# A change to a kernel

A Trainium2 kernel in raw Bass. Each change is traced through the code before it is run; then its result is given, and at the end why.

## The inputs

From the reference program:

~~~python
D_MODEL = 1024
BATCH = 1
SEQ = 128
DEPTH = 1
DEC_BATCH = 1
DEC_SEQ = 512
PAST_LEN = 128
GRID_W = 64
CHUNK = GRID_W
N_HEADS = 4
HEAD_DIM = 256
D_MLSTM = N_HEADS * HEAD_DIM
N_FGROUPS = 4
FGROUP_DIM = 128
D_FOURIER = N_FGROUPS * FGROUP_DIM
N_EXPERTS = 16
N_EGROUPS = 4
EXPERTS_PER_GROUP = N_EXPERTS // N_EGROUPS
TOP_K = 2
D_EXPERT = 512
ALPHA = (2 * DEPTH) ** 0.25
BETA = (8 * DEPTH) ** -0.25
LN_EPS = 1e-6
SPLIT_POINTS = (D_MLSTM, 2 * D_MLSTM, 3 * D_MLSTM, 4 * D_MLSTM, 4 * D_MLSTM + D_FOURIER,
                4 * D_MLSTM + D_FOURIER + D_MODEL, 4 * D_MLSTM + D_FOURIER + 2 * D_MODEL)
GATE_OFFSET = 4 * D_MLSTM + D_FOURIER + 2 * D_MODEL
N_IN = GATE_OFFSET + 4 * N_HEADS
kernel_name = "mlstm_fnet_gated_moe_diffusion_step"
_drawn_inputs = setup_inputs
def setup_inputs(seed: int = 0) -> dict:
    key = jax.random.key(seed)
    ks = jax.random.split(key, 26)
    nrm = lambda k, shape, s: jax.random.normal(k, shape, jnp.float32) * s
    b_in = nrm(ks[8], (DEPTH, N_IN), 0.02)
    f_bias = jax.random.uniform(ks[9], (DEPTH, 2 * N_HEADS), jnp.float32, 3.0, 6.0)
    b_in = b_in.at[:, GATE_OFFSET + 2 * N_HEADS:].add(f_bias)
    return {
        "x_prompt": nrm(ks[0], (BATCH, SEQ, D_MODEL), 1.0),
        "x_sample": nrm(ks[1], (DEC_BATCH, DEC_SEQ, D_MODEL), 1.0),
        "state_C": nrm(ks[2], (DEC_BATCH, DEPTH, 2, N_HEADS, HEAD_DIM, HEAD_DIM), 0.1),
        "state_n": nrm(ks[3], (DEC_BATCH, DEPTH, 2, N_HEADS, HEAD_DIM), 0.1),
        "state_m": nrm(ks[4], (DEC_BATCH, DEPTH, 2, N_HEADS), 1.0),
        "c": nrm(ks[5], (DEC_BATCH, D_MODEL), 1.0),
        "c_ctx": nrm(ks[6], (D_MODEL,), 1.0),
        "w_in": nrm(ks[7], (DEPTH, D_MODEL, N_IN), D_MODEL ** -0.5),
        "b_in": b_in,
        "w_a": nrm(ks[10], (DEPTH, D_MLSTM, D_MODEL), D_MLSTM ** -0.5),
        "w_b": nrm(ks[11], (DEPTH, D_FOURIER, D_MODEL), D_FOURIER ** -0.5),
        "w_out": nrm(ks[12], (DEPTH, D_MODEL, D_MODEL), BETA * D_MODEL ** -0.5),
        "g_head": 1.0 + nrm(ks[13], (DEPTH, D_MLSTM), 0.02),
        "ln1_g": 1.0 + nrm(ks[14], (DEPTH, D_MODEL), 0.02),
        "ln1_b": nrm(ks[15], (DEPTH, D_MODEL), 0.02),
        "ln2_g": 1.0 + nrm(ks[16], (DEPTH, D_MODEL), 0.02),
        "ln2_b": nrm(ks[17], (DEPTH, D_MODEL), 0.02),
        "w_ada": nrm(ks[18], (DEPTH, D_MODEL, 6 * D_MODEL), 0.5 * D_MODEL ** -0.5),
        "b_ada": nrm(ks[19], (DEPTH, 6 * D_MODEL), 0.02),
        "w_router": nrm(ks[20], (D_MODEL, N_EXPERTS), D_MODEL ** -0.5),
        "b_router": nrm(ks[21], (N_EXPERTS,), 0.01),
        "w_gate": nrm(ks[22], (DEPTH, N_EXPERTS, D_MODEL, D_EXPERT), D_MODEL ** -0.5),
        "w_up": nrm(ks[23], (DEPTH, N_EXPERTS, D_MODEL, D_EXPERT), D_MODEL ** -0.5),
        "w_down": nrm(ks[24], (DEPTH, N_EXPERTS, D_EXPERT, D_MODEL), BETA * D_EXPERT ** -0.5),
    }
def setup_inputs(seed=0):
    import zlib
    import numpy as np
    out = dict(_drawn_inputs(seed))
    spreads = {}
    factors = {'state_C': 8.0,
     'state_n': 8.0,
     'state_m': 8.0,
     'g_head': 46.721,
     'ln2_g': 23.254,
     'ln2_b': 23.386,
     'b_router': 19.143}
    for name, (base, spread) in spreads.items():
        noise = np.random.default_rng([zlib.crc32(name.encode()), seed]).standard_normal(out[name].shape)
        drawn = base * np.exp(spread * noise) if base else spread * noise
        out[name] = __import__('jax').numpy.asarray(drawn.astype(out[name].dtype))
    for name, factor in factors.items():
        out[name] = (out[name] * factor).astype(out[name].dtype)
    return out
~~~

## The kernel

This version passes the check below. Parts that the changes do not touch are left out, as marked.

~~~python
from contextlib import ExitStack
import numpy as np
import concourse.bass as bass
from concourse import mybir
F32 = mybir.dt.float32
F32R = mybir.dt.float32r
I32 = mybir.dt.int32
ALU = mybir.AluOpType
ACT = mybir.ActivationFunctionType
AX = mybir.AxisListType.X
P = 128
D = 1024
KT = D // P
TL, TC = 512, 128
T = TL + TC
NT = T // P
# ... lines 17 to 23 left out
DE = 512
SLOT_TILES = (2 * T + E * (P - 1)) // P
ROW_TILES = SLOT_TILES + 1
# ... lines 27 to 44 left out
def build(nc, a):
    ctx = ExitStack()
    with ctx:
        def sb(name, shape, dt=F32):
            return ctx.enter_context(nc.sbuf_tensor(name, shape, dt))
# ... lines 50 to 56 left out
        Z_AT = -(-nc.sbuf_base // 32) * 32
# ... lines 58 to 67 left out
        hT_hi = at("hT_hi", [P, KT, T], R1_AT)
        hT_lo = at("hT_lo", [P, KT, T], R3_AT)
# ... lines 70 to 101 left out
        four_q = zf[:, U_AT + 2 * HALF:U_AT + 2 * (HALF + ODD)].rearrange("p (n t) -> p n t", n=2)
        four_pc = zf[:, U_AT + 1024:U_AT + 1280].rearrange("p (n t) -> p n t", n=2)
        four_qc = zf[:, U_AT + 1280:U_AT + 1536].rearrange("p (n t) -> p n t", n=2)
        wb_mid = zf[0:NG, U_AT + 1536:U_AT + 2560]
        wa_sb = r2[:, :].rearrange("p (k n) -> p k n", k=KT)
        K2_AT = ZK * T + 2 * NL * HALF + 3 * P
        wb_near = [zf[:, K2_AT:K2_AT + 1024], zf[:, 4 * T:4 * T + 1024]]
        wb_far = [[zf[:, K2_AT + 1024 + b * 512:K2_AT + 1536 + b * 512] for b in range(2)],
                  [zf[:, K2_AT + 2048:K2_AT + 2560], zf[:, ZV * T + 4112:ZV * T + 4624]]]
        wb_even = r1[:, 0:2048].rearrange("p (n d) -> p n d", n=2)
        wb_odd = r1[:, 2048:4096].rearrange("p (n d) -> p n d", n=2)
        yb_mix = [r3[:, 4096 + s * 512:4608 + s * 512] for s in range(2)]
        wa_lo = at("wa_lo", [P, KT, D], R2_AT)
        wa_hi = [at(f"wa_hi{n}", [P, KT, P], a) for n, a in enumerate((Z_AT + 4 * 13312, Z_AT + 4 * 14336, R1_AT + 4 * 4096))]
        yin_hi = at("yin_hi", [P, KT, T], Z_AT + 4 * 8192)
        yin_lo = at("yin_lo", [P, KT, T], Z_AT + 4 * ZO * T)
        wo_raw = [zf[:, n * 8192:n * 8192 + 4096].rearrange("p (k n) -> p k n", k=KT) for n in range(2)]
        wo_lo = [at(f"wo_lo{n}", [P, KT, 512], Z_AT + 4 * (n * 8192)) for n in range(2)]
        wo_hi = [at(f"wo_hi{n}", [P, KT, 512], Z_AT + 4 * (n * 8192 + 4096)) for n in range(2)]
        merged_hi = at("merged_hi", [P, KT, T], Z_AT + 4 * ZGB * T)
        merged_lo = at("merged_lo", [P, KT, T], Z_AT + 4 * ZGA * T)
        xr = r3[:, :].rearrange("p (t d) -> p t d", t=NT)
        rows1 = r2[:, :].rearrange("p (r d) -> p r d", r=8)
        LN_SEEN, FIN_SEEN = 2, 2 + NT
        ROW_TILE = (NL, NL, None, None, 0, 0, 1, 1, 2, 2, 3, 3)
        G1L, G1C, S2L, S2C, H2L, H2C, LN1G, LN1B = range(8)
        h2 = r1[:, 0:5120].rearrange("p (t d) -> p t d", t=NT)
        h2T = [zf[:, 16384 + s * 1024:16384 + (s + 1) * 1024].rearrange("p (k t) -> p k t", k=KT) for s in range(2)]
        prob = r2[:, 0:80].rearrange("p (t e) -> p t e", t=NT)
        rt = r2[:, 80:560].rearrange("p (n t e) -> p n t e", n=6, t=NT)
        rs = r2[:, 560:800].rearrange("p (n g) -> p n g", n=12)
        cnt5 = r2[:, 800:880].rearrange("p (e t) -> p e t", e=E)
        est = r2[:, 880:944].rearrange("p (n e) -> p n e", n=4)
        tile_ge = r2[:, 1664:1924].rearrange("p (n j) -> p n j", j=ROW_TILES)
        in_tile = r2[:, 3328:3588].rearrange("p (n j) -> p n j", j=ROW_TILES)
        in_row_r = at("in_row_r", [P, 2 * NT, P], R2_AT + 4 * 2048)
        in_tile_r = at("in_tile_r", [P, 2 * NT, ROW_TILES], R2_AT + 4 * 3328)
        chosen_r = at("chosen_r", [P, NT * E], R2_AT + 4 * 480)
        before_r = at("before_r", [P, P], Z_AT + 4 * 23552)
        ones_r = at("ones_r", [P, P], Z_AT + 4 * 23680)
        tile_f, row_f = r2[:, 3600:3610], r2[:, 3616:3626]
        NC = P + 2 * ROW_TILES + 2 * NT
        const_i = zf[:, 22528:22528 + NC].bitcast(I32)
        const_f = zf[:, 22784:22784 + NC]
        row_less, tile_first, tile_next = const_f[:, 0:P], const_f[:, P:P + ROW_TILES], const_f[:, P + ROW_TILES:P + 2 * ROW_TILES]
        tok_f = const_f[:, P + 2 * ROW_TILES:NC]
        g_hl = at("g_hl", [P, 2, KT, DE], Z_AT)
        u_hl = at("u_hl", [P, 2, KT, DE], Z_AT + 4 * 25088)
        d_hl = at("d_hl", [P, 2, 4, D], R2_AT)
        g_raw, u_raw, d_raw = zf[:, 18432:22528], zf[:, 8192:12288], zf[:, 12288:16384]
        hg = zf[:, 22528:23552]
        hgT_hl = at("hgT_hl", [P, 2, D], R1_AT)
        aT_hl = at("aT_hl", [P, 2, DE], R1_AT + 4 * 2048)
        y_sb = r1[:, 3072:4096]
        act_a = r1[:, 4096:4608]
        silu_g = r1[:, 4608:5120]
        d_end = at("d_end", [P, 2, 4, D], Z_AT + 4 * 8192)
        aT_end = at("aT_end", [P, 2, DE], Z_AT + 4 * 23552)
        y_end = r1[:, 2048:3072]
        rows2 = zf[:, 25088:29184].rearrange("p (r d) -> p r d", r=4)
        G2L, G2C, LN2G, LN2B = range(4)
        yg = [[zf[:, (2 * t + k) * 1024:(2 * t + k + 1) * 1024] for k in range(2)] for t in range(NT)]
        fin_w = r1[:, 0:2 * NT * P].rearrange("p (n q) -> p n q", q=P)
        fin_junk = zf[:, 10240:11264]
        ident = sb("ident", [P, P])
        mask_neg = sb("mask_neg", [P, 2, P])
        before = sb("before", [P, P])
        pick = sb("pick", [P, 4])
        ones = sb("ones", [P, P])
        zeros = sb("zeros", [P, P])
        row_keep = sb("row_keep", [P, 1])
        neg_keep = sb("neg_keep", [P, 1])
        cols = sb("cols", [P, 92])
        cond = sb("cond", [P, 16])
        mcols = sb("mcols", [P, 16, 2])
        gbias = sb("gbias", [GR, 2])
        m0_col = sb("m0_col", [GR, 1])
        m0_bc = sb("m0_bc", [P, 8])
        neg_m = sb("neg_m", [GR, T])
        four_mid = neg_m[0:NG, 0:HALF]
        dc = sb("dc", [P, 8, P])
        ctx_inv = sb("ctx_inv", [P, 16])
        a_col = sb("a_col", [P, NT, GR])
        em_col = sb("em_col", [P, NT, GR])
        w_col = sb("w_col", [P, 8])
        den = sb("den", [P, 4])
        bn = sb("bn", [P, 20, 6])
        mv = sb("mv", [P, 20, 2])
        rstd = sb("rstd", [P, 20])
        mv4 = mv[:, :, :].rearrange("p (t h) c -> p t h c", h=H)
        rstd4 = rstd[:, :].rearrange("p (t h) -> p t h", h=H)
        alpha_rstd = sb("alpha_rstd", [P, NT])
        fin_mean = sb("fin_mean", [P, NT])
        fin_sq = sb("fin_sq", [P, NT])
        eps_col = sb("eps_col", [P, 1])
        wr_sb = sb("wr_sb", [P, KT, E])
        br_bc = sb("br_bc", [P, E])
        rev4 = sb("rev4", [P, EPG])
        thresh = sb("thresh", [P, NT])
        last_tile = sb("last_tile", [1, E], I32)
        slot_f = sb("slot_f", [P, 2, NT])
        slot_i = sb("slot_i", [P, 2 * NT], I32)
        wtok = sb("wtok", [P, 2, NT])
        slot_tok = sb("slot_tok", [P, ROW_TILES], I32)
        tok_cell = sb("tok_cell", [P, 1], I32)
        bank = [pb(f"bank{n}") for n in range(8)]
        pool_setup = sem("pool_setup")
        stack_loaded = sem("stack_loaded")
        x_loaded = sem("x_loaded")
        misc_loaded = sem("misc_loaded")
        raw_full = [sem(f"raw_full{s}") for s in range(2)]
        w_hi = sem("w_hi")
        w_lo = sem("w_lo")
        w_used = sem("w_used")
        ada_first_full = [sem(f"ada_first_full{s}") for s in range(4)]
        ada_end_full = [sem(f"ada_end_full{s}") for s in range(4)]
        h_side = sem("h_side")
        ada_full = [sem(f"ada_full{s}") for s in range(2)]
        ada_mm = sem("ada_mm")
        ada_dve = sem("ada_dve")
        late_mm = sem("late_mm")
        wgate_hi = sem("wgate_hi")
        wgate_lo = sem("wgate_lo")
        h_full = sem("h_full")
        h_hi = sem("h_hi")
        cols_ready = sem("cols_ready")
        cond_ready = sem("cond_ready")
        mod_ready = sem("mod_ready")
        mod_stored = sem("mod_stored")
        ln1_loaded = sem("ln1_loaded")
        cols_turned = sem("cols_turned")
        mcols_ready = sem("mcols_ready")
        xT_loaded = (x_loaded, sem("xT_rest_loaded"))
        hT_ready = sem("hT_ready")
        wgate_ready = sem("wgate_ready")
        gates_mm = sem("gates_mm")
        gates_out = sem("gates_out")
        z_mm = sem("z_mm")
        z_out = sem("z_out")
        z_out2 = sem("z_out2")
        act_chain = sem("act_chain")
        dve_chain = sem("dve_chain")
        pool_chain = sem("pool_chain")
        gate_exp = sem("gate_exp")
        gate_abs = sem("gate_abs")
        gate_rows = sem("gate_rows")
        gate_turned = sem("gate_turned")
        gate_cols = sem("gate_cols")
        r2_loaded = sem("r2_loaded")
        rows_turned = sem("rows_turned")
        rows_act = sem("rows_act")
        rows_dve = sem("rows_dve")
        s_mm = sem("s_mm")
        m_mm = sem("m_mm")
        md_ready = sem("md_ready")
        d_ready = sem("d_ready")
        p_ready = sem("p_ready")
        unit_mm = sem("unit_mm")
        unit_out = sem("unit_out")
        ctx_mm = sem("ctx_mm")
        ctx_md = sem("ctx_md")
        ctx_d = sem("ctx_d")
        ctx_p = sem("ctx_p")
        ctx_wv = sem("ctx_wv")
        ctx_num_mm = sem("ctx_num_mm")
        ctx_num_out = sem("ctx_num_out")
        state_mm = sem("state_mm")
        state_out = sem("state_out")
        state_done = [sem(f"state_done{s}") for s in range(4)]
        state_stored = [state_done[s] for s in (0, 1, 2, 2, 3, 3)]
        n_stored = sem("n_stored")
        small_stored = sem("small_stored")
        four_loaded = sem("four_loaded")
        four_a_mm = sem("four_a_mm")
        four_a_out = sem("four_a_out")
        four_mm = sem("four_mm")
        four_out = sem("four_out")
        var_ready = sem("var_ready")
        std_ready = sem("std_ready")
        hn_ready = sem("hn_ready")
        hn_turned = sem("hn_turned")
        hn_scaled = sem("hn_scaled")
        yin_ready = sem("yin_ready")
        wb_loaded = sem("wb_loaded")
        wb_folded = sem("wb_folded")
        yb_copied = sem("yb_copied")
        wo_loaded = sem("wo_loaded")
        yin_hi_done = sem("yin_hi_done")
# ... lines 290 to 315 left out
        g_hi, u_hi, d_hi = sem("g_hi"), sem("u_hi"), sem("d_hi")
# ... lines 317 to 352 left out
        def _(sp):
# ... lines 354 to 377 left out
            def load_raws(i, late):
                for s in range(2):
                    sp.wait_ge(w_lo, 4 * i + 2 * s - 2)
                    load_raw(a["w_in_blocks"], 2 * i + s, s)
                    if late:
# ... lines 383 to 472 left out
        def _(pool):
# ... lines 474 to 531 left out
            nc.gpsimd.iota(const_i[:, P:P + ROW_TILES], pattern=[[P, ROW_TILES]], base=0, channel_multiplier=0).then_inc(pool_chain, 1)
            nc.gpsimd.iota(const_i[:, P + ROW_TILES:P + 2 * ROW_TILES], pattern=[[1, ROW_TILES]], base=1, channel_multiplier=0).then_inc(pool_chain, 1)
            nc.gpsimd.iota(const_i[:, P + 2 * ROW_TILES:NC], pattern=[[0, 2], [P, NT]], base=0, channel_multiplier=1).then_inc(pool_chain, 1)
# ... lines 535 to 540 left out
            def gather(j):
                nc.gpsimd.tensor_copy(tok_cell[:, :], slot_tok[:, bass.ds(j, 1)]).then_inc(cell_ready, 1)
                pool.wait_ge(cell_ready, j)
                pool.sem_inc(waited, 1)
                nc.gpsimd.indirect_dma_start(hg, None, h2_d, bass.IndirectOffsetOnAxis(ap=tok_cell[:, :], axis=0)).then_inc(hg_full, 16)
            nc.gpsimd.indirect_dma_start(hg, None, h2_d, bass.IndirectOffsetOnAxis(ap=slot_tok[:, 0:1], axis=0)).then_inc(hg_full, 16)
# ... lines 547 to 554 left out
            for tt in range(NT):
                for k in range(2):
                    nc.gpsimd.indirect_dma_start(yg[tt][k], None, y_d[0:SLOT_TILES * P, :], bass.IndirectOffsetOnAxis(ap=slot_i[:, k * NT + tt:k * NT + tt + 1], axis=0)).then_inc(yg_loaded[tt], 16)
        @block.scalar
        def _(act):
# ... lines 560 to 574 left out
            for k in range(KT):
# ... lines 576 to 587 left out
                A(hT_hi[:, k, :], h_tmp[k % 2], ACT.Copy).then_inc(h_hi, 1)
# ... lines 589 to 630 left out
            for j in range(8):
                last = A(dc[:, j, :], dc[:, j, :], ACT.Exp, bias=a_col[:, NL, gate_row(j):gate_row(j) + 1])
# ... lines 633 to 644 left out
            def decay(q):
# ... lines 646 to 655 left out
                for s in range(NL):
                    A(dp[q % 2][:, s, s * P:(s + 1) * P], md[:, s * P:(s + 1) * P], ACT.Exp, bias=a_col[:, s, r:r + 1])
                    lo, hi = ((s + 1) * P, TL) if d == 0 else (0, s * P)
                    if hi > lo:
                        A(dp[q % 2][:, s, lo:hi], bank[4][:, lo:hi], ACT.Exp, bias=a_col[:, s, r:r + 1])
# ... lines 661 to 739 left out
            for tt in range(NT + 2):
# ... lines 741 to 752 left out
                if tt == NT:
                    act.wait_ge(o_mm, 2 * NT)
                    split_high(g_hl, g_raw, wg_full, g_hi, 0, halves=(0,))
# ... lines 756 to 759 left out
            split_high(g_hl, g_raw, wg_full, g_hi, 0, halves=(1,))
# ... lines 761 to 775 left out
            def step(j, e, first=False, last_of_expert=False, last_of_all=False, split=False):
# ... lines 777 to 782 left out
                if last_of_expert:
                    split_high(g_hl, g_raw, wg_full, g_hi, e + 1)
# ... lines 785 to 832 left out
            for tt in range(NT):
                y = yg[tt][0]
                act.wait_ge(fin_in, tt + 1)
                then(A(fin_junk, y, ACT.Identity, scale=-1.0 / D, accum_out=fin_mean[:, tt:tt + 1]))
                then(A(fin_junk, y, ACT.Square, bias=fin_mean[:, tt:tt + 1], accum_out=fin_sq[:, tt:tt + 1]))
                A(rstd[:, tt:tt + 1], fin_sq[:, tt:tt + 1], ACT.Sqrt, scale=1.0 / D, bias=eps_col[:, 0:1]).then_inc(std_ready, 1)
        @block.tensor
        def _(pe):
            MM = nc.tensor.matmul
# ... lines 842 to 847 left out
            def three(dst, sta, mov, start, stop):
                MM(dst, sta(0), mov(0), start=start, stop=False)
                MM(dst, sta(0), mov(1), start=False, stop=False)
                return MM(dst, sta(1), mov(0), start=False, stop=stop)
# ... lines 852 to 858 left out
            for s in range(2):
                pe.wait_ge(ada_first_full[2 * s], 16)
                for k in range(4):
                    MM(bank[s][0:2, :], cond_k[:, k, :], ada_first[s][:, k, :], start=(k == 0), stop=False)
            pe.wait_ge(pool_setup, 7)
            for s in range(2):
                pe.wait_ge(ada_dve, 8 * s + 8)
                for c in range(2):
                    last = MM(bank[s][0:2, :], pick[:, 2 * c:2 * c + 2], ada_acc[s][c], start=False, stop=(c == 1))
# ... lines 868 to 870 left out
            def end_ada(s, b, half):
                pe.wait_ge(ada_end_full[s], 16)
                for k in range(KT):
                    last = MM(bank[b][0:2, half * 256:half * 256 + 256], cond_k[:, k, :], ada_end[s][:, k, :], start=(k == 0), stop=(k == KT - 1))
# ... lines 875 to 878 left out
            for c in range(2):
                last = MM(bank[0][0:2, 0:256], pick[:, 2 * c:2 * c + 2], ada_acc[0][c][:, 0:256], start=(c == 0), stop=(c == 1))
# ... lines 881 to 890 left out
            for k in range(KT):
                pe.wait_ge(hT_ready, k + 1)
                hl = (hT_hi, hT_lo)
# ... lines 894 to 896 left out
            def reduce_late(m, s):
                pe.wait_ge(ada_dve, 16 * m + 48)
                for c in range(2):
                    last = MM(bank[4 + s][0:2, :], pick[:, 2 * c:2 * c + 2], ada_acc[s][c], start=(c == 0), stop=(c == 1))
                last.then_inc(late_mm, 1)
            def z_block(b, first=False, late=False, halves=None):
                hl = (hT_hi, hT_lo)
                for f in range(4):
# ... lines 905 to 915 left out
                    if late and f % 2 == 1:
                        reduce_late(2 * b + f // 2, f // 2)
            z_block(0, first=True, late=True)
            z_block(1, late=True)
# ... lines 920 to 924 left out
            with pe.Fori(2, LATE_ADA // 2) as i:
                z_block(i, late=True)
# ... lines 927 to 931 left out
            def minus_m(dst, j, lo, hi):
                r = gate_row(j)
                return MM(dst, ident[0:GR, r:r + 1].to_broadcast([GR, P]), neg_m[:, lo:hi], start=True, stop=True)
            pe.wait_ge(gate_cols, 2)
            for h in range(H):
                for b in range(2):
                    MM(bank[4][:, h * P:(h + 1) * P], z[:, ZK + 2 * h + b, TL:T], z[:, ZQ + 2 * h + b, TL:T], start=(b == 0), stop=(b == 1))
# ... lines 939 to 945 left out
            def ctx_nums(d):
                for h in range(H):
                    MM(bank[4 + h][:, 0:257], dc[:, 4 * d + h, :], vaug[:, NL, h, :], start=True, stop=True).then_inc(ctx_num_mm, 1)
# ... lines 949 to 963 left out
            def states():
                pe.wait_ge(ctx_wv, 8)
                for s in range(2):
                    pe.wait_ge(ctx_num_out, 6 + s)
                    for i in range(2):
                        h = 2 * s + i
                        last = MM(bank[5 + s][0:2, i * HD:(i + 1) * HD], w_col[:, h:8:4], ktok[:, h * HD:(h + 1) * HD], start=True, stop=True)
                    last.then_inc(state_mm, 1)
                for q in range(8):
# ... lines 973 to 977 left out
                    for vb in range(2):
                        last = MM(bank[5 + (q + 2) % 3][:, vb * HD:(vb + 1) * HD], wv[d * 4 + h][:, vb * P:(vb + 1) * P], ktok[:, h * HD:(h + 1) * HD], start=True, stop=True)
                    last.then_inc(state_mm, 1)
            def scores(h):
                for s in range(NL):
                    for b in range(2):
                        last = MM(bank[s][:, :], z[:, ZK + 2 * h + b, s * P:(s + 1) * P], z[:, ZQ + 2 * h + b, 0:TL], start=(b == 0), stop=(b == 1))
# ... lines 985 to 989 left out
            def units(q):
# ... lines 991 to 993 left out
                for tt in range(NL):
# ... lines 995 to 998 left out
                    for n, s in enumerate(range(tt + 1) if d == 0 else range(tt, NL)):
                        MM(dst, dec[:, s, tt * P:(tt + 1) * P], vaug[:, s, h, :], start=(n == 0), stop=False)
                    for b in range(2):
                        last = MM(dst, qs[q % 2][:, b, tt * P:(tt + 1) * P], c0T[:, j, b, :], start=False, stop=(b == 1))
# ... lines 1003 to 1021 left out
            for tt in range(NT):
                if tt >= 2:
                    pe.wait_ge(four_a_out, tt - 1)
                for g in range(NG):
                    last = MM(bank[tt % 2][:, g * P:(g + 1) * P], z[:, ZU + g, tt * P:(tt + 1) * P], t128_sb[:, 0:P], start=True, stop=True)
# ... lines 1027 to 1030 left out
            def even(dst, n):
                for s in range(NL):
                    last = MM(dst, pair(s, 0, n), four_l[:, 0, s, :], start=(s == 0), stop=(s == NL - 1))
                return last
            def odd(dst, n):
                for s in range(NL):
                    last = MM(dst, pair(s, 1, n), four_l[:, 1, s, 1:HALF - 1], start=(s == 0), stop=(s == NL - 1))
# ... lines 1038 to 1057 left out
            for n in range(2):
                MM(bank[1][:, n * P:(n + 1) * P], pair(NL, 0, n), cos_c, start=True, stop=True)
            for n in range(2):
                last = MM(bank[1][:, (2 + n) * P:(3 + n) * P], pair(NL, 1, n), sin_c, start=True, stop=True)
# ... lines 1062 to 1065 left out
            for n in range(2):
                last = MM(bank[0][:, (2 + n) * P:(3 + n) * P], pair(NL, 1, n), cos_c, start=True, stop=True)
            last.then_inc(four_mm, 1)
            pe.wait_ge(four_out, 2)
            for s in range(NL):
                last = MM(bank[3][0:NG, 0:HALF], four_a[:, s, 1, :, 0:1].rearrange("p g o -> p (g o)"), four_l[:, 0, s, :], start=(s == 0), stop=(s == NL - 1))
            last.then_inc(four_mm, 1)
            turn_hn(6)
            turn_hn(7)
            pe.wait_ge(four_out, 8)
            pe.wait_ge(wb_folded, 6)
            pe.wait_ge(four_loaded, 48)
            YB = ((0, 1, 2), (3, 4, 5))
            def y_b(m, bc, bb):
                w = slice(m * P, (m + 1) * P)
                for n in range(2):
                    MM(bank[bb][:, 0:HALF], wb_even[:, n, w], four_p[:, n, :], start=(n == 0), stop=False)
                MM(bank[bb][:, 0:HALF], wb_mid[:, w], four_mid[:, :], start=False, stop=True)
                for n in range(2):
                    MM(bank[bb][:, HALF:TL], wb_odd[:, n, w], four_q[:, n, :], start=(n == 0), stop=(n == 1))
                for n in range(2):
                    MM(bank[bc][:, TH:TH + P], wb_even[:, n, w], four_pc[:, n, :], start=(n == 0), stop=False)
                for n in range(2):
                    MM(bank[bc][:, TH:TH + P], wb_odd[:, n, w], four_qc[:, n, :], start=False, stop=(n == 1))
            yin_hl = (yin_hi, yin_lo)
            def y_a(m, ba, bc):
                pe.wait_ge(w_lo, NZ + m + 1)
                for half, b in ((0, ba), (1, bc)):
                    for k in range(KT):
                        if m + half == 0:
                            pe.wait_ge(yin_lo_done, k + 1)
                        last = three(bank[b][:, 0:TH], lambda n: wa_hi[m % 3][:, k, :] if n == 0 else wa_lo[:, k, m * P:(m + 1) * P],
                                     lambda n: yin_hl[n][:, k, half * TH:(half + 1) * TH], k == 0, k == KT - 1)
                last.then_inc(y_mm, 1)
            for m in range(KT):
                ba, bc, bb = YB[m % 2]
                if m == 0:
                    y_b(0, bc, bb)
                    pe.wait_ge(yin_ready, KT)
                    y_b(1, *YB[1][1:])
                elif m >= 2:
                    pe.wait_ge(y_gated, m - 1)
                    y_b(m, bc, bb)
                y_a(m, ba, bc)
            OB = (6, 7, 0, 1)
            def router(tt):
                for n in range(2):
                    pe.wait_ge(h2_ready, 2 * tt + n + 1)
                    if tt >= 1:
                        pe.wait_ge(h2T_ready, 2 * tt - 1 + n)
                    for k in range(4):
                        last = turn(bank[2 + n][:, k * P:(k + 1) * P], h2[:, tt, (4 * n + k) * P:(4 * n + k + 1) * P])
                    last.then_inc(h2_turned, 1)
                for k in range(KT):
                    pe.wait_ge(h2T_ready, 2 * tt + k // 4 + 1)
                    last = MM(bank[4][:, tt * E:(tt + 1) * E], h2T[tt % 2][:, k, :], wr_sb[:, k, :], start=(k == 0), stop=(k == KT - 1))
                last.then_inc(logits_mm, 1)
            pe.wait_ge(y_gated, KT)
            pe.wait_ge(misc_loaded, 16 * 10)
            for n in range(2):
                for tt in range(NT):
                    i = n * NT + tt
                    if i >= 4:
                        pe.wait_ge(o_out, i - 3)
                    for k in range(KT):
                        if tt == 0:
                            pe.wait_ge(wo_lo_done, n * KT + k + 1)
                        if i == 0:
                            pe.wait_ge(merged_lo_done, k + 1)
                        last = three(bank[OB[i % 4]][:, :], lambda i: (merged_hi, merged_lo)[i][:, k, tt * P:(tt + 1) * P],
                                     lambda i: (wo_hi, wo_lo)[i][n][:, k, :], k == 0, k == KT - 1)
                    last.then_inc(o_mm, 1)
                    if n == 1 and tt >= 2:
                        router(tt - 2)
            for tt in range(NT - 2, NT):
                router(tt)
            def spin(count, b):
                for _ in range(count):
                    MM(bank[b][:, 0:P], before[:, :], ones[:, :], start=True, stop=True)
            spin(20, 6)
            pe.wait_ge(routing_in, 1)
            for t in range(1, NT + 1):
                MM(bank[5][:, t * E:(NT + 1) * E], ones_r[:, :], chosen_r[:, 0:(NT + 1 - t) * E], start=(t == 1), stop=False)
            MM(bank[5][:, E:NT * E], before_r[:, :], chosen_r[:, E:NT * E], start=False, stop=False)
            last = MM(bank[5][:, 0:E], before_r[:, :], chosen_r[:, 0:E], start=False, stop=True)
            last.then_inc(routing_mm, 1)
            spin(24, 6)
            pe.wait_ge(routing_in, 2)
            for n in range(2 * NT):
                last = MM(bank[7][:, 0:ROW_TILES], in_row_r[:, n, :], in_tile_r[:, n, :], start=(n == 0), stop=(n == 2 * NT - 1))
            last.then_inc(routing_mm, 1)
            def turn_rows(j):
                pe.wait_ge(hg_full, 16 * j + 16)
                for n in range(2):
                    for k in range(4):
                        last = turn(bank[2 + n][:, k * P:(k + 1) * P], hg[:, (4 * n + k) * P:(4 * n + k + 1) * P])
                last.then_inc(hg_turned, 1)
            def project(dst, hl, lo, e):
                for k in range(KT):
                    if k % 4 == 0:
                        pe.wait_ge(lo, 2 * e + k // 4 + 1)
                    last = three(dst[:, :], lambda n: hgT_hl[:, n, k * P:(k + 1) * P], lambda n: hl[:, n, k, :], k == 0, k == KT - 1)
                return last
            def turn_a():
                for f in range(4):
                    last = turn(bank[4][:, f * P:(f + 1) * P], act_a[:, f * P:(f + 1) * P])
                last.then_inc(a_turned, 1)
            def down(n, e, end=False):
                aT = aT_end if end else aT_hl
                hl = d_end if isinstance(e, int) and e == E - 1 else d_hl
                pe.wait_ge(aT_ready, n)
                for b in range(2):
                    for f in range(4):
                        if b == 0 and f % 2 == 0:
                            pe.wait_ge(d_lo, 2 * e + f // 2 + 1)
                        last = three(bank[(0 if end else 5) + b][:, :], lambda n: aT[:, n, f * P:(f + 1) * P], lambda n: hl[:, n, f, b * 512:(b + 1) * 512], f == 0, f == 3)
                    if end or b == 1:
                        last.then_inc(down_mm, 1)
            def step(j, e, e_before, last_of_all=False):
                pe.wait_ge(hgT_ready, j + 1)
                pe.wait_ge(silu_ready, j)
                project(bank[0], g_hl, g_lo, e).then_inc(gate_mm, 1)
                pe.wait_ge(a_ready, j)
                turn_a()
                project(bank[1], u_hl, u_lo, e).then_inc(up_mm, 1)
                if last_of_all:
                    pe.wait_ge(aT_ready, j)
                    pe.wait_ge(a_ready, j + 1)
                    turn_a()
                else:
                    turn_rows(j + 1)
                pe.wait_ge(silu_ready, j + 1)
                down(j, e_before)
            pe.wait_ge(table_ready, 1)
            pe.wait_ge(slots_ready, 1)
            last = first_last(pe)
            spin(18, 6)
            turn_rows(0)
            pe.wait_ge(hgT_ready, 1)
            project(bank[0], g_hl, g_lo, 0).then_inc(gate_mm, 1)
            project(bank[1], u_hl, u_lo, 0).then_inc(up_mm, 1)
            turn_rows(1)
            with pe.Fori(1, MAX_TILES) as t:
                with pe.If(t < last + 1):
                    step(t, 0, 0)
            with pe.Fori(1, E - 1) as e:
                lo, last = tiles_of(pe, e)
                step(lo, e, e - 1)
                with pe.If(lo < last):
                    with pe.Fori(1, MAX_TILES) as t:
                        with pe.If(lo + t < last + 1):
                            step(lo + t, e, e)
            lo, last = tiles_of(pe, E - 1)
            with pe.If(last < lo + 1):
                step(lo, E - 1, E - 2, last_of_all=True)
                down(last + 1, E - 1, end=True)
            with pe.If(lo < last):
                step(lo, E - 1, E - 2)
                with pe.Fori(1, MAX_TILES - 1) as t:
                    with pe.If(lo + t < last):
                        step(lo + t, E - 1, E - 1)
                step(last, E - 1, E - 1, last_of_all=True)
                down(last + 1, E - 1, end=True)
            pe.wait_ge(fin_diag, 2 * NT)
            spin(44, 2)
            for tt in range(NT):
                pe.wait_ge(yg_loaded[tt], 32)
                if tt >= 2:
                    pe.wait_ge(fin_scaled, tt - 1)
                for n in range(2):
                    for k in range(2):
                        last = MM(bank[2 * (tt % 2) + n][:, :], fin_w[:, k * NT + tt, :], yg[tt][k][:, n * 512:(n + 1) * 512], start=(k == 0), stop=(k == 1))
                    last.then_inc(fin_mm, 1)
        @block.vector
        def _(dve):
# ... lines 1241 to 1251 left out
            def h_low(k):
                dve.wait_ge(h_hi, k + 1)
                V.tensor_tensor(hT_lo[:, k, :], h_tmp[k % 2], hT_hi[:, k, :].bitcast(F32), ALU.subtract).then_inc(hT_ready, 1)
# ... lines 1255 to 1359 left out
            def z_block(b, last=False, late=False, first=False, fourth=False, fifth=False, gate=False):
                for f in range(4):
# ... lines 1362 to 1367 left out
                    if late or (fifth and f == 0):
                        if f % 2 == 0 and not (first and f == 0):
                            late_mod(2 * b + f // 2 - 1, (f // 2 + 1) % 2)
                    if late and not (fourth and f >= 2):
                        late_half(2 * b + f // 2 + 1, (f // 2 + 1) % 2, b + 1 + f // 2, f % 2)
            late_half(0, 0, 1, 1)
            z_block(0, late=True, first=True)
            gate_stage()
            z_block(1, late=True)
            dve.wait_ge(gate_turned, 1)
            V.tensor_copy(a_col[:, :, :], bank[6][:, 0:5 * GR].rearrange("p (t g) -> p t g", t=NT)).then_inc(gate_cols, 1)
            z_block(2, late=True)
            z_block(3, late=True, fourth=True)
# ... lines 1381 to 1608 left out
            split_low(g_hl, g_raw, g_hi, g_lo, 0, halves=(0,))
# ... lines 1610 to 1649 left out
            V.tensor_scalar_mul(alpha_rstd[:, :], rstd[:, 0:NT], ALPHA).then_inc(dve_chain, 1)
# ... lines 1651 to 1660 left out
            for k, n in enumerate((0, 2)):
                then(V.tensor_tensor(rt[:, 4], rt[:, 3], rt[:, n], ALU.mult))
                then(V.tensor_reduce(slot_f[:, k, :], rt[:, 4], AX, ALU.add))
            V.tensor_scalar_add(last_tile[:, :], est[0:1, 1, :], -1.0).then_inc(slots_ready, 1)
            slots = slot_f[:, :, :].rearrange("p k t -> p (k t)")
# ... lines 1666 to 1670 left out
            then(V.tensor_tensor(tile_ge, along(slots, ROW_TILES), by_slot(tile_first, ROW_TILES), ALU.is_ge))
            then(V.tensor_reduce(tile_f, tile_ge, AX, ALU.add))
            then(V.scalar_tensor_tensor(out=row_f, in0=tile_f, scalar=-float(P), in1=slots, op0=ALU.mult, op1=ALU.add))
            then(V.tensor_tensor(in_tile, along(tile_f, ROW_TILES), by_slot(tile_next, ROW_TILES), ALU.is_equal))
            V.tensor_tensor(in_tile_r[:, :, :], in_tile, along(tok_f, ROW_TILES), ALU.mult).then_inc(dve_chain, 1)
# ... lines 1676 to 1678 left out
            then(V.tensor_copy(slot_i[:, :], slots))
# ... lines 1680 to 1682 left out
            V.tensor_copy(slot_tok[:, :], bank[7][:, 0:ROW_TILES]).then_inc(table_ready, 1)
            split_low(g_hl, g_raw, g_hi, g_lo, 0, halves=(1,))
            split_low(u_hl, u_raw, u_hi, u_lo, 0, halves=(0,))
            for k, top in enumerate((0, 2)):
                then(V.tensor_tensor(rs[:, 8 + k, :], rs[:, top, :], rs[:, 7, :], ALU.mult))
                then(V.tensor_reduce(wtok[:, k, :], rs[:, 8 + k, :].rearrange("p (t g) -> p t g", g=EG), AX, ALU.add))
# ... lines 1689 to 1706 left out
            def step(j, e, first=False, last_of_expert=False, last_of_all=False, split=False):
                if not first:
                    aT_low(j)
                if last_of_expert:
                    split_low(g_hl, g_raw, g_hi, g_lo, e + 1)
# ... lines 1712 to 1743 left out
            for tt in range(NT):
                x = xr[:, tt, :]
                then(V.scalar_tensor_tensor(out=x, in0=x, scalar=mv[:, tt, 0:1], in1=rows1[:, LN1G, :], op0=ALU.subtract, op1=ALU.mult))
                V.scalar_tensor_tensor(out=x, in0=x, scalar=alpha_rstd[:, tt:tt + 1], in1=rows1[:, LN1B, :], op0=ALU.mult, op1=ALU.add).then_inc(x1_ready, 1)
# ... lines 1748 to 1754 left out
            for k in range(2):
                for tt in range(NT):
                    V.tensor_scalar(fin_w[:, k * NT + tt, :], ident[:, :], wtok[:, k, tt:tt + 1], None, ALU.mult).then_inc(fin_diag, 1)
# ... lines 1758 to 1772 left out
            for tt in range(NT):
# ... lines 1774 to 1778 left out
                then(V.scalar_tensor_tensor(out=out, in0=y, scalar=fin_mean[:, tt:tt + 1], in1=rows2[:, LN2G, :], op0=ALU.add, op1=ALU.mult))
# ... lines 1780 to 1816 left out
~~~

## The check

Each version is built for the chip and then run in the instruction-level simulator with its race detector on. The run must end, and the outputs must be finite and agree with the reference within bounds. A version can fail by a data race, a semaphore race, a deadlock, NaN or inf, wrong values, a read of memory that it has not written, or a refusal by the build. The simulator fills memory that was never written with NaN and refuses most reads of bytes that still belong to an earlier tile.

## Change 1, to the kernel above

~~~diff
--- before.py
+++ after.py
@@ -1149,7 +1149,12 @@
             MM(bank[5][:, E:NT * E], before_r[:, :], chosen_r[:, E:NT * E], start=False, stop=False)
             last = MM(bank[5][:, 0:E], before_r[:, :], chosen_r[:, 0:E], start=False, stop=True)
             last.then_inc(routing_mm, 1)
-            spin(24, 6)
+            pe.wait_ge(g_hi, 1)
+            homes = (hT_hi, hT_lo, g_hl[:, 0])
+            for sta in homes:
+                for mov in homes:
+                    for k in range(3):
+                        MM(bank[6][:, :], sta[:, k, 0:P], mov[:, k, 0:512], start=True, stop=True)
             pe.wait_ge(routing_in, 2)
             for n in range(2 * NT):
                 last = MM(bank[7][:, 0:ROW_TILES], in_row_r[:, n, :], in_tile_r[:, n, :], start=(n == 0), stop=(n == 2 * NT - 1))
~~~

### Trace

1. The diff has one hunk, in the PE program between `last.then_inc(routing_mm, 1)` and `pe.wait_ge(routing_in, 2)`.
 - `spin(24, 6)` goes: 24 products of `before` and `ones` into `bank[6][:, 0:P]`, with no wait or increment.
 - `pe.wait_ge(g_hi, 1)` comes in.
 - 3 x 3 x 3 = 27 matmuls come in. They read `hT_hi`, `hT_lo` and `g_hl[:, 0]` and write all 512 columns of bank 6. No increment is added.

2. Shapes. `hT_hi` and `hT_lo` are [P, 8, 640]. `sta[:, k, 0:P]` is [128, 128] and `mov[:, k, 0:512]` is [128, 512]. `g_hl` is [P, 2, 8, 512], so `g_hl[:, 0]` is [P, 8, 512] and column 512 is its exact end. The output is 512 fp32, which is 2 KiB, one bank. All three homes come from `at(...)` calls with no dtype argument, so they share one dtype. The products pair these views in the same way as `three`, which already multiplies such views. The body of `at` is left out. Shapes close.

3. Could the new wait deadlock? `g_hi` is raised by ACT in `split_high(g_hl, g_raw, wg_full, g_hi, 0, halves=(0,))`, behind `act.wait_ge(o_mm, 2 * NT)`. PE raises `o_mm` ten times in the n, tt loops, before this point. The vector program also has `split_low(g_hl, g_raw, g_hi, g_lo, 0, halves=(0,))` ahead of the slot work that produces `in_tile_r`, so the later routing already depended on this first half. The second half comes only after the ACT loop, but the threshold is 1, not 2. The weight DMA's waits are left out; nothing printed makes it depend on the removed spin. No cycle appears.

4. Does `g_hi >= 1` cover the bytes read from `g_hl`? The reads take k = 0, 1, 2 of part 0, words 0 to 1535 from Z_AT. `project` waits for `2 * e + k // 4 + 1`, so a half is four values of k, and half 0 covers k = 0..3. The body of `split_high` is left out, including its increment count. With one increment per half, as the low-part counts indicate, the three slices are finished. Only ACT is seen raising `g_hi`, in program order, so no other increment is seen to meet the wait.

5. What do `hT_hi` and `hT_lo` hold now? `hT_hi` sits at R1_AT, where `h2 = r1[:, 0:5120]` lives. The largest word read is 2*640 + 511 = 1791, inside h2 tiles 0 and 1. `router(0)` and `router(1)` wait for `h2_ready` 1 to 4, and the last router waits for 10. The h2 writes are therefore complete before these reads.
 `hT_lo` is at R3_AT, where `xr = r3[:, :]` lives; words 0 to 1791 are its tiles 0 and 1. The norm behind h2 needs the complete residual row, so the `h2_ready` waits also stand behind those writes, though the writing lines are left out. These are stale names over live finite data, not unwritten memory.

6. Can a later writer overtake the reads? The next writer of R1 seen is `hgT_hl`, words 0 to 2047, overlapping directly. It is made from the turned rows that `turn_rows(0)` announces with `hg_turned`. PE issues that after the 27 products, and the Trainium skill states that matmuls start and complete in program order. `fin_w` comes later still.
 In R3, `out=x` with `x = xr[:, tt, :]` follows `rows_low(0)` in the vector program, and `rows_low(0)` consumes the PE result of `turn_rows(0)`. In Z, the next `split_high` for expert e + 1 runs in a step, after this PE block. No unordered write is seen.

7. Bank 6 grows from columns 0:128 to the whole bank. Is a reader still there? `OB = (6, 7, 0, 1)`: bank 6 holds i = 0, 4, 8, and i = 8 is n = 1, tt = 3. `router(3)` waits `h2_ready` 7 and 8, which need that output taken from the bank. The earlier `spin(20, 6)` already needed the same order, since a collision goes by bank and quadrant. Routing uses banks 5 and 7. The next meaningful use is `down`, with b = 1 and f == 0 as start, so it overwrites; the later `spin(18, 6)` starts afresh too.

8. Can the scratch values reach an output? Bank 6 is not read before `down` restarts it. Every operand is finite. The h2 and xr bytes were written through fp32 names while the products use the `hT` names; the numerical result is discarded. Whether the builder tests rounding by address rather than by name is not shown, and the Trainium skill does not say. The declared `hT_hi` name has its own ACT producer, `A(hT_hi[:, k, :], ...)`.

9. Removing the spin takes away only delay; no wait counted it. The riskiest new access is `hT_lo` over the residual in R3, closed by `pe.wait_ge(h2_ready, 2 * tt + n + 1)` before and the late `x1_ready` pass after. The remaining doubts are the unseen split body and the operand check. The forecast is a pass.

Verdict before the run: it passes the check (chance of passing: 83 in 100).

### Result

The version read memory that it had not written, or went out of bounds.

~~~text
RuntimeError: Attempt to read data for sbuf tensor hT_hi_49 (id: 10) accessed memory that's potentially conflicting with
  - r1 (line 49, 
~~~

## Trying a fix

The message refuses a read through `hT_hi` (printed as `hT_hi_49`, id 10) because its bytes potentially conflict with `r1`. Line 49, the `return` in `sb`, belongs to `r1`; the rest is cut. `hT_hi` starts at `R1_AT`, and the new operands reach word 2*640 + 511 = 1791. `h2 = r1[:, 0:5120]` covers those words, and the `router` waits show that h2 has replaced hT there. Finite bytes do not help: the old name no longer owns them. The line `homes = (hT_hi, hT_lo, g_hl[:, 0])` set it off. `hT_lo` repeats the slip over `xr` in `r3`. A repair needs operands still owned by their name. `g_hl[:, 0]` suits all 27 products: `g_hi` announces it, and `h2` and `xr` are views of another dtype, perhaps not pairable with it.

~~~diff
--- before.py
+++ after.py
@@ -1151,5 +1151,5 @@
             last.then_inc(routing_mm, 1)
             pe.wait_ge(g_hi, 1)
-            homes = (hT_hi, hT_lo, g_hl[:, 0])
+            homes = [g_hl[:, 0]] * 3
             for sta in homes:
                 for mov in homes:
~~~

Both stale names leave the products, and the count, width, wait and bank stay as changed. `g_hl` slices 0 to 2 are pairable as in `project`, and PE order places these reads before the products whose results later steps consume. The remaining risk is the left-out `split_high`: one increment must cover k = 0 to 3, as the `g_lo` counts suggest. Full-width bank 6 writes are a smaller risk, since the h2 waits likely cover its last reader. Chance of passing: 88 in 100.

The patched version passed the check.

The run confirms that no refusal remains once both stale names are gone, though `hT_lo` was never refused alone; the patched version was not run on a chip. The fault is cured at the price of variety: three distinct products, each issued nine times, instead of 27. "one increment must cover k = 0 to 3" asks too much, since only 0 to 2 are read. That `g_hi` announces them rests on the left-out `split_high`.

## Why change 1 failed

The deciding rule is the stated check: most reads of bytes held by another tile are refused, these matmul operands' among them, whatever they contain and whether or not the result is used. Before the change, the printed uses of `hT_hi` ended with the gate and `z_block` code of PE, and `spin(24, 6)` read only `before` and `ones`.

As far as the code shows, only the checker objects: the discarded products reach no output.

The trace in hindsight. Step 5 reached the place and closed it wrongly: "These are stale names over live finite data, not unwritten memory." It assumed that ordered, finite bytes may be read through any name. The check lists a refusal of bytes held by another tile apart from the NaN fill of memory never written. Step 5 itself had both facts needed, the `R1_AT` overlap and the `h2_ready` waits.

Step 8 excused the names because the result is discarded, weighing only rounding. A discarded product still performs its reads. The producer it cites, `A(hT_hi[:, k, :], ...)`, wrote bytes that h2 had replaced by the time of the new read.

Step 9 named `hT_lo` as the riskiest access and closed it on ordering, which answers a race and not ownership; `hT_hi` comes first in `homes`. Step 4's doubt about `g_hl` did not decide the case: the patched version keeps those reads behind the same wait and passes. The address arithmetic in step 5 holds.

To carry over. When added instructions read an old name whose address has since been reused, find the tensor that wrote those bytes last. Views of one tensor count as that tensor: the message names `r1`, not its view `h2`. Under this checker, correct ordering and a discarded result do not excuse a read through another tensor placed over those bytes.
